# A change to a kernel

A Trainium2 kernel in Tile. Each change is traced through the code before it is run; then its result is given, and at the end why.

## The inputs

From the reference program:

~~~python
D_MODEL = 1024
BATCH = 1
SEQ = 256
DEPTH = 2
CHUNK = 64
D_FF = 4096
LN_EPS = 1e-5
NORM_EPS = 1e-6
H_A = 4
DK_A = 128
DV_A = 128
CONV_K = 4
A_QK = H_A * DK_A
A_V = H_A * DV_A
H_B = 4
D_B = 128
B_PREV = 8
REL_CLIP = 128
B_W = H_B * D_B
H_C = 8
HKV_C = 2
G_C = H_C // HKV_C
D_C = 64
WINDOW = 128
C_PREV = WINDOW // CHUNK
C_Q = H_C * D_C
C_KV = HKV_C * D_C
N_BRANCH = 3
IN_SPLITS = (A_QK, A_QK, A_V, H_A, H_A, A_V, B_W, B_W, B_W, C_Q, C_KV, C_KV)
D_IN = sum(IN_SPLITS)
kernel_name = 'hybrid_chunk_streaming_block'
_drawn_inputs = setup_inputs
def setup_inputs(seed: int = 0) -> dict:
    key = jax.random.key(seed)
    keys = list(jax.random.split(key, 32))
    f32 = jnp.float32
    L, D = DEPTH, D_MODEL
    sub_scale = (8.0 * DEPTH) ** -0.25
    def nrm(shape, scale):
        return jax.random.normal(keys.pop(), shape, f32) * scale
    def gain(shape):
        return 1.0 + nrm(shape, 0.02)
    x = nrm((BATCH, SEQ, D), 1.0)
    ln1_g = gain((L, D))
    ln1_b = nrm((L, D), 0.02)
    w_ff1_in = nrm((L, D, 2 * D_FF), D ** -0.5)
    w_ff1_out = nrm((L, D_FF, D), D_FF ** -0.5 * sub_scale)
    w_in = nrm((L, D, D_IN), D ** -0.5)
    b_in = nrm((L, D_IN), 0.02)
    conv_w = nrm((L, CONV_K, 2 * A_QK + A_V), CONV_K ** -0.5)
    a_log = jnp.log(jax.random.uniform(keys.pop(), (L, H_A), f32, 1.0, 16.0))
    dt = jnp.exp(jax.random.uniform(keys.pop(), (L, H_A), f32, math.log(1e-3), math.log(1e-1)))
    dt_bias = dt + jnp.log(-jnp.expm1(-dt))
    gdn_norm_g = gain((L, DV_A))
    rel_bias = nrm((L, H_B, CHUNK + REL_CLIP), 0.1)
    sinks = nrm((L, H_C), 0.5)
    w_gate = nrm((L, D, N_BRANCH * D), D ** -0.5)
    b_gate = nrm((L, N_BRANCH * D), 0.02)
    w_br_a = nrm((L, A_V, D), A_V ** -0.5 * sub_scale)
    w_br_b = nrm((L, B_W, D), B_W ** -0.5 * sub_scale)
    w_br_c = nrm((L, C_Q, D), C_Q ** -0.5 * sub_scale)
    w_out = nrm((L, D, D), D ** -0.5 * sub_scale)
    ln2_g = gain((L, D))
    ln2_b = nrm((L, D), 0.02)
    w_ff2_in = nrm((L, D, 2 * D_FF), D ** -0.5)
    w_ff2_out = nrm((L, D_FF, D), D_FF ** -0.5 * sub_scale)
    ln3_g = gain((L, D))
    ln3_b = nrm((L, D), 0.02)
    return {'x': x, 'ln1_g': ln1_g, 'ln1_b': ln1_b, 'w_ff1_in': w_ff1_in, 'w_ff1_out': w_ff1_out,
            'w_in': w_in, 'b_in': b_in, 'conv_w': conv_w, 'a_log': a_log, 'dt_bias': dt_bias,
            'gdn_norm_g': gdn_norm_g, 'rel_bias': rel_bias, 'sinks': sinks, 'w_gate': w_gate,
            'b_gate': b_gate, 'w_br_a': w_br_a, 'w_br_b': w_br_b, 'w_br_c': w_br_c, 'w_out': w_out,
            'ln2_g': ln2_g, 'ln2_b': ln2_b, 'w_ff2_in': w_ff2_in, 'w_ff2_out': w_ff2_out,
            'ln3_g': ln3_g, 'ln3_b': ln3_b}
def setup_inputs(seed=0):
    import zlib
    import numpy as np
    out = dict(_drawn_inputs(seed))
    spreads = {}
    factors = {'b_in': 8.0,
     'a_log': 3.836,
     'gdn_norm_g': 41.926,
     'rel_bias': 8.0,
     'sinks': 35.649,
     'b_gate': 8.0,
     'w_br_b': 2.682}
    for name, (base, spread) in spreads.items():
        noise = np.random.default_rng([zlib.crc32(name.encode()), seed]).standard_normal(out[name].shape)
        drawn = base * np.exp(spread * noise) if base else spread * noise
        out[name] = jnp.asarray(drawn.astype(out[name].dtype))
    for name, factor in factors.items():
        out[name] = (out[name] * factor).astype(out[name].dtype)
    return out
~~~

## The kernel

This version passes the check below.

~~~python
import numpy as np
import concourse.bacc as _bacc
import concourse.bass as bass
import concourse.tile as tile
from concourse import mybir
from concourse.bass_utils import run_bass_kernel_spmd
F32 = mybir.dt.float32
F32R = mybir.dt.float32r
AF = mybir.ActivationFunctionType
ALU = mybir.AluOpType
AX = mybir.AxisListType
L = 2
D = 1024
S = 256
DFF = 4096
CH = 64
ALPHA = (2.0 * L) ** 0.25
NG1 = 648
NG2 = 29
NG2P = 14
C_ID, C_SU, C_ON, C_INC, C_STR, C_LV, C_ABS, C_EYE = 0, 128, 256, 512, 576, 640, 768, 1152
NCONST = 1408
P_B2, P_BG, P_CW, P_NG = 0, 29, 53, 101
NPAR = 102
R_AL, R_DT, R_SK, R_B1 = 0, 4, 8, 16
NROW = 16 + NG1
def _constants():
    c = np.zeros((128, NCONST), np.float32)
    p = np.arange(128)
    same = (p[:, None] // CH) == (p[None, :] // CH)
    c[:, C_ID:C_ID + 128] = np.eye(128)
    c[:, C_SU:C_SU + 128] = same & (p[:, None] > p[None, :])
    c[0:64, C_ON:C_ON + 128] = 1.0
    c[64:128, C_ON + 128:C_ON + 256] = 1.0
    i = np.arange(CH)
    c[:, C_INC:C_INC + 64] = i[None, :] >= (p[:, None] % CH)
    c[:, C_STR:C_STR + 64] = i[None, :] > (p[:, None] % CH)
    for n, s in enumerate((16, 32)):
        r, q = p[:, None] % CH, i[None, :]
        m = (r // (2 * s) == q // (2 * s)) & ((r // s) % 2 == 0) & ((q // s) % 2 == 1)
        c[:, C_LV + 64 * n:C_LV + 64 * n + 64] = m
    k0 = np.arange(128)
    k1 = np.arange(256)
    for col, q, k in ((0, p, k0), (128, p + 128, k1)):
        dc = q[:, None] // CH - k[None, :] // CH
        d = np.abs(q[:, None] - k[None, :]).astype(np.float32)
        c[:, C_ABS + col:C_ABS + col + len(k)] = np.where((dc >= 0) & (dc <= 2), d, 1e30)
    c[:, C_EYE:C_EYE + 256] = np.eye(16).reshape(1, 256)
    return c
def _g2_columns():
    r = np.arange(128)
    t = []
    for h in range(4):
        t += [512 + 128 * h + r, 128 * h + r]
    t += [1024 + 128 * h + r for h in range(4)]
    t += [1544 + 128 * h + r for h in range(4)]
    for h in range(4):
        t += [2056 + 128 * h + r, 2568 + 128 * h + r]
    t += [4104 + r]
    for g in range(4):
        t += [3592 + ((r // 64) * 4 + g) * 64 + r % 64]
    return np.concatenate(t)
def _g1_columns():
    return np.concatenate([np.arange(1536, 1544), np.arange(4232, 4360), np.arange(3080, 3592)])
class Ring:
    def __init__(self, nc, pool):
        self.nc = nc
        self.pool = pool
    def tile(self, n=2048):
        return self.pool.tile([128, n], F32, tag="raw", name="raw")
    def half(self, raw, w, tags=("hi", "lo")):
        nc = self.nc
        hi = self.pool.tile([128, w], F32R, tag=tags[0], name="hi")
        lo = self.pool.tile([128, w], F32R, tag=tags[1], name="lo")
        nc.scalar.activation(out=hi, in_=raw, func=AF.Copy)
        nc.vector.tensor_tensor(out=lo, in0=raw, in1=hi.bitcast(F32), op=ALU.subtract)
        return hi, lo
    def chunk(self, src, n=2048, w=1024, tags=None):
        raw = self.tile(n)
        self.last = self.nc.sync.dma_start(out=raw, in_=src)
        return [self.half(raw[:, j * w:j * w + w], w, tags[j] if tags else ("hi", "lo")) for j in range(n // w)]
RING = ("hi", "lo")
EXTRA = (("kd", "vn"), ("oa", "vz"))
OTHER = (("ob0", "ob1"), ("oc0", "oc1"))
NLAST = 6
NFIRST = 3
TAIL = 1
class Build:
    def __init__(self, nc, tc, pool, psum, dram, a):
        self.nc, self.tc, self.pool, self.psum, self.a = nc, tc, pool, psum, a
        self.ring = Ring(nc, pool)
        self.con = pool.tile([128, NCONST], F32, name="con")
        self.nh = pool.tile([128, 16], F32, name="nh")
        nc.vector.memset(self.nh, -0.5)
        self.en = pool.tile([128, 8], F32, name="en")
        nc.vector.memset(self.en, float(np.e))
        self.dram = [dram.tile([128, 512], F32, tag=f"d{i}", name=f"d{i}") for i in range(3)]
        self.ident = self.con[:, C_ID:C_ID + 128]
        self.xh = pool.tile([128, 8, S], F32R, name="xh")
        self.xl = pool.tile([128, 8, S], F32R, name="xl")
        self.xs = [[x[:, k] for k in range(8)] for x in (self.xh, self.xl)]
        self.x = pool.tile([128, 2, D], F32, name="x")
    def tl(self, shape, tag, dt=F32):
        return self.pool.tile(shape, dt, tag=tag, name=tag)
    def ps(self, shape, tag):
        return self.psum.tile(shape, F32, tag=tag, name=tag)
    def split(self, hi, lo, src, scale=1.0):
        nc = self.nc
        nc.scalar.activation(out=hi, in_=src, func=AF.Copy, scale=scale)
        if scale == 1.0:
            nc.vector.tensor_tensor(out=lo, in0=src, in1=hi.bitcast(F32), op=ALU.subtract)
        else:
            nc.vector.scalar_tensor_tensor(out=lo, in0=src, scalar=scale, in1=hi.bitcast(F32), op0=ALU.mult, op1=ALU.subtract)
    def first(self, wi):
        nc = self.nc
        nc.scalar.activation(out=self.tl([128, 16], "pq"), in_=self.nh, func=AF.Silu)
        x0 = self.tl([128, 8, S], "kq")
        raw = [self.ring.tile() for j in range(2)]
        for k in range(8):
            j, c = k // 4, slice(k % 4 * 512, k % 4 * 512 + 512)
            nc.sync.dma_start(out=x0[:, k], in_=self.a["xT"][:, k])
            nc.sync.dma_start(out=raw[j][:, c], in_=wi[j][:, c])
        ps = [self.ps([128, S], "acc") for n in range(4)]
        hl = None
        for k in range(8):
            self.split(self.xh[:, k], self.xl[:, k], x0[:, k])
            if k % 2 == 0:
                hl = [self.tl([128, 2, 4, 128], n, F32R) for n in RING]
            c = slice(k % 4 * 512, k % 4 * 512 + 512)
            self.split(hl[0][:, k % 2], hl[1][:, k % 2], raw[k // 4][:, c].rearrange("p (n c) -> p n c", n=4))
            for n in range(4):
                self.mm3(ps[n], hl[0][:, k % 2, n], hl[1][:, k % 2, n], self.xh[:, k], self.xl[:, k], k == 0, k == 7)
        return ps
    def second(self):
        nc = self.nc
        nc.sync.dma_start(out=self.con, in_=self.a["con"])
        for t in range(2):
            nc.sync.dma_start(out=self.x[:, t], in_=self.a["x"][t * 128:(t + 1) * 128, :])
        self.residual()
    def third(self):
        nc = self.nc
        z = self.tl([128, 512], "sq")
        nc.vector.memset(z, 0.0)
        for i in (1, 2):
            nc.sync.dma_start(out=self.dram[i], in_=z)
    def residual(self):
        for t in range(2):
            self.nc.gpsimd.tensor_scalar(out=self.x[:, t], in0=self.x[:, t], scalar1=ALPHA, scalar2=None, op0=ALU.mult)
    def mm3(self, out, wh, wl, xh, xl, start, stop):
        mm = self.nc.tensor.matmul
        mm(out, wh, xh, start=start, stop=False)
        mm(out, wh, xl, start=False, stop=False)
        mm(out, wl, xh, start=False, stop=stop)
    def wide(self, out, w, xh, xl, nk):
        n = 0
        for hi, lo in w:
            for o in range(0, hi.shape[1], 128):
                ct, k = divmod(n, nk)
                self.mm3(out[:, ct], hi[:, o:o + 128], lo[:, o:o + 128], xh[k], xl[k], k == 0, k == nk - 1)
                n += 1
    def rows(self, acc, t, g, w, start, stop, hs=(0, 1)):
        mm = self.nc.tensor.matmul
        c = slice(t * 128, t * 128 + 128)
        n = acc[0].shape[1]
        for i, (x, y) in enumerate(((g[0], w[0]), (g[0], w[1]), (g[1], w[0]))):
            for h in hs:
                mm(acc[h], x[:, c], y[:, h * n:h * n + n], start=start and i == 0, stop=stop and i == 2)
    def finish(self, acc, gs, ws, scale, gb, last, start=False):
        n = len(ws)
        for t in range(2):
            for i in range(n - TAIL):
                self.rows(acc[t], t, gs[i], ws[i], start and i == 0, False)
            for h in range(2):
                for i in range(n - TAIL, n):
                    self.rows(acc[t], t, gs[i], ws[i], False, i == n - 1, (h,))
            self.norm(t, acc[t], scale, gb, last)
        if not last:
            self.residual()
    def ffn(self, wi, wo, lnp, first, last):
        nc = self.nc
        if not first:
            lng = self.load_ln(lnp)
        acc = None
        g = []
        def gate(gg, gate, up):
            s = self.tl(list(gg.shape), "cv")
            nc.scalar.activation(out=s, in_=gate, func=AF.Silu)
            nc.vector.tensor_tensor(out=gg, in0=s, in1=up, op=ALU.mult)
        n0 = 2 if first else NFIRST
        if first:
            ps = self.first(wi)
            for u in range(2):
                gg = self.tl([128, S], "th")
                gate(gg, ps[2 * u], ps[2 * u + 1])
                t = self.tl([128, 2, S], "g", F32R)
                self.split(t[:, 0], t[:, 1], gg)
                g.append((t[:, 0], t[:, 1]))
        else:
            tags = (OTHER + (RING,) * 4)[:2 * n0]
            ws, ps = [], []
            for u in range(n0):
                ws.append(self.ring.chunk(wi[u], tags=tags[2 * u:2 * u + 2]))
                ps.append(self.ps([128, 2, S], "acc" if u < 2 else "mm"))
                g.append(self.tl([128, 2, S], "g", F32R))
            for t in range(2):
                c = slice(t * 128, t * 128 + 128)
                for u in range(n0):
                    for k in range(8):
                        hi, lo = [w[:, (k % 4) * S:(k % 4) * S + S] for w in ws[u][k // 4]]
                        self.mm3r(ps[u][:, t], self.xs[0][k][:, c], self.xs[1][k][:, c], hi, lo, k == 0, k == 7)
                    gg = self.tl([128, 128], "th")
                    gate(gg, ps[u][:, t, 0:128], ps[u][:, t, 128:256])
                    tp = self.ps([128, 128], "sm")
                    nc.tensor.transpose(tp, gg, self.ident)
                    self.split(g[u][:, 0, c], g[u][:, 1, c], tp)
            g = [(t[:, 0], t[:, 1]) for t in g]
        for u in range(n0, 32):
            w = self.ring.chunk(wi[u])
            if first and u in (6, 8, 10):
                with self.tc.issue_after(self.ring.last.ins):
                    if u == 6:
                        self.second()
                    elif u == 8:
                        self.third()
                    else:
                        lng = self.load_ln(lnp, nc.sync)
            ps = self.ps([128, 2, S], "mm")
            self.wide(ps, w, self.xs[0], self.xs[1], 8)
            gg = self.tl([128, S], "th")
            gate(gg, ps[:, 0], ps[:, 1])
            t = self.tl([128, 2, S], "g", F32R)
            self.split(t[:, 0], t[:, 1], gg)
            g.append((t[:, 0], t[:, 1]))
            j = u // 2 - 1
            if u % 2 == 1 and u >= 3 and 2 * j < 32 - NLAST:
                if acc is None:
                    acc = [[self.ps([128, 512], "acc") for h in range(2)] for t in range(2)]
                for i, w in enumerate(self.ring.chunk(wo[j])):
                    for t in range(2):
                        self.rows(acc[t], t, g[2 * j + i], w, j == 0 and i == 0, False)
        tags = (EXTRA + (RING,) * 4)[:NLAST]
        ws = []
        for n in range(NLAST // 2):
            ws += self.ring.chunk(wo[16 - NLAST // 2 + n], tags=tags[2 * n:2 * n + 2])
        self.finish(acc, g[32 - NLAST:], ws, 0.5, lng, last)
    def mm3r(self, out, xh, xl, wh, wl, start, stop):
        mm = self.nc.tensor.matmul
        mm(out, xh, wh, start=start, stop=False)
        mm(out, xh, wl, start=False, stop=False)
        mm(out, xl, wh, start=False, stop=stop)
    def load_ln(self, lnp, q=None):
        gb = self.tl([128, 2, D], "kq")
        for i in range(2):
            (q or self.nc.gpsimd).dma_start(out=gb[:, i], in_=lnp[i].partition_broadcast(128))
        return gb
    def norm(self, t, acc, scale, gb, last):
        nc = self.nc
        y = self.x[:, t]
        st = self.tl([128, 2, 6], "st")
        hs = [slice(h * 512, h * 512 + 512) for h in range(2)]
        for h, c in enumerate(hs):
            nc.vector.scalar_tensor_tensor(out=y[:, c], in0=acc[h], scalar=scale, in1=y[:, c], op0=ALU.mult, op1=ALU.add)
            nc.vector.bn_stats(out=st[:, h], in_=y[:, c])
        mv = self.tl([128, 2], "mv")
        nc.vector.bn_aggr(out=mv, in_=st)
        ve = self.tl([128, 1], "ve")
        nc.vector.tensor_scalar(out=ve, in0=mv[:, 1:2], scalar1=1e-5, scalar2=None, op0=ALU.add)
        rs = self.tl([128, 1], "rs")
        nc.gpsimd.tensor_tensor(out=rs, in0=ve, in1=self.nh[:, 0:1], op=ALU.pow)
        for h, c in enumerate(hs):
            nc.vector.scalar_tensor_tensor(out=y[:, c], in0=y[:, c], scalar=mv[:, 0:1], in1=gb[:, 0, c], op0=ALU.subtract, op1=ALU.mult)
        for h, c in enumerate(hs):
            nc.vector.scalar_tensor_tensor(out=y[:, c], in0=y[:, c], scalar=rs, in1=gb[:, 1, c], op0=ALU.mult, op1=ALU.add)
            if last:
                nc.sync.dma_start(out=self.a["out"][t * 128:(t + 1) * 128, c], in_=y[:, c])
                continue
            tp = self.ps([128, 4, 128], "sm")
            for k in range(4):
                nc.tensor.transpose(tp[:, k], y[:, h * 512 + k * 128:h * 512 + k * 128 + 128], self.ident)
            k = slice(4 * h, 4 * h + 4)
            q = slice(t * 128, t * 128 + 128)
            self.split(self.xh[:, k, q], self.xl[:, k, q], tp)
    def pow(self, out, in_, n):
        self.nc.gpsimd.tensor_tensor(out=out, in0=in_, in1=self.nh[:, 0:n], op=ALU.pow)
    def diagonal(self, d, i):
        return bass.AP(d.tensor, d.offset + (i // 4) * 64 * 512 + (i % 4) * (16 * 512 + 16), [[64, 8], [512, 16], [1, 16]])
    def exp8(self, out, in_):
        self.nc.gpsimd.tensor_tensor(out=out, in0=self.en.rearrange("p (t h) -> p t h", t=2), in1=in_, op=ALU.pow)
    def mixer(self, l):
        nc, a = self.nc, self.a
        V, A, G, T = nc.vector, nc.scalar, nc.gpsimd, nc.tensor
        tl, ps, ring, con = self.tl, self.ps, self.ring, self.con
        xh, xl = self.xh, self.xl
        par = tl([128, NPAR], "par")
        q0 = nc.sync if l == 0 else G
        q0.dma_start(out=par, in_=a["par"][l])
        row = tl([128, NROW], "row")
        q0.dma_start(out=row, in_=a["row"][l].partition_broadcast(128))
        hbg = tl([128, 24], "hbg")
        V.tensor_scalar(out=hbg, in0=par[:, P_BG:P_BG + 24], scalar1=0.5, scalar2=None, op0=ALU.mult)
        b2 = par[:, P_B2:P_B2 + NG2]
        pg = [[ps([128, 324], "acc") for h in range(2)] for t in range(2)]
        ws = []
        tags = OTHER + (RING,) * 6
        for j in range(4):
            ws += ring.chunk(a["wg1"][l, j], 2 * NG1, NG1, tags[2 * j:2 * j + 2])
        for t, k in [(0, k) for k in range(7)] + [(1, 0), (0, 7)] + [(1, k) for k in range(1, 8)]:
            self.rows(pg[t], t, (xh[:, k], xl[:, k]), ws[k], k == 0, k == 7)
        g1 = tl([128, 2, NG1], "g1")
        for t in range(2):
            for h in range(2):
                w = slice(h * 324, h * 324 + 324)
                V.tensor_tensor(out=g1[:, t, w], in0=pg[t][h], in1=row[:, R_B1 + h * 324:R_B1 + h * 324 + 324], op=ALU.add)
        vb = g1[:, :, 136:648]
        vc = g1[:, :, 8:136]
        be = tl([128, 2, 4], "be")
        V.tensor_scalar(out=be, in0=g1[:, :, 0:4], scalar1=-1.0, scalar2=None, op0=ALU.mult)
        self.exp8(be, be)
        V.tensor_scalar(out=be, in0=be, scalar1=1.0, scalar2=None, op0=ALU.add)
        V.reciprocal(out=be, in_=be)
        xx = tl([128, 2, 4], "xx")
        V.tensor_tensor(out=xx, in0=g1[:, :, 4:8], in1=row[:, R_DT:R_DT + 4].unsqueeze(1).to_broadcast([128, 2, 4]), op=ALU.add)
        ee = tl([128, 2, 4], "ee")
        V.scalar_tensor_tensor(out=ee, in0=xx, scalar=-1.0, in1=xx, op0=ALU.mult, op1=ALU.min)
        self.exp8(ee, ee)
        sd = tl([128, 2, 4], "sd")
        V.tensor_scalar(out=sd, in0=ee, scalar1=2.0, scalar2=None, op0=ALU.add)
        V.reciprocal(out=sd, in_=sd)
        sv = tl([128, 2, 4], "sv")
        V.tensor_tensor(out=sv, in0=ee, in1=sd, op=ALU.mult)
        s2 = tl([128, 2, 4], "s2")
        V.tensor_tensor(out=s2, in0=sv, in1=sv, op=ALU.mult)
        lp = tl([128, 2, 4], "lp")
        V.tensor_scalar(out=lp, in0=s2, scalar1=1.0 / 15, scalar2=None, op0=ALU.mult)
        for n in (13, 11, 9, 7, 5, 3):
            V.scalar_tensor_tensor(out=lp, in0=lp, scalar=1.0 / n, in1=s2, op0=ALU.add, op1=ALU.mult)
        V.scalar_tensor_tensor(out=lp, in0=lp, scalar=1.0, in1=sv, op0=ALU.add, op1=ALU.mult)
        V.tensor_scalar(out=xx, in0=xx, scalar1=0.0, scalar2=None, op0=ALU.max)
        V.scalar_tensor_tensor(out=xx, in0=lp, scalar=2.0, in1=xx, op0=ALU.mult, op1=ALU.add)
        ea = tl([128, 4], "ea")
        G.tensor_tensor(out=ea, in0=self.en[:, 0:4], in1=row[:, R_AL:R_AL + 4], op=ALU.pow)
        gt = tl([128, 2, 4], "gt")
        V.scalar_tensor_tensor(out=gt, in0=xx, scalar=-1.0, in1=ea.unsqueeze(1).to_broadcast([128, 2, 4]), op0=ALU.mult, op1=ALU.mult)
        g8 = gt.rearrange("p t h -> p (t h)")
        def m64(c0):
            return con[:, c0:c0 + 64].unsqueeze(1).to_broadcast([128, 8, 64])
        gm = tl([128, 8, 64], "gm")
        V.tensor_tensor(out=gm, in0=g8.unsqueeze(2).to_broadcast([128, 8, 64]), in1=m64(C_INC), op=ALU.mult)
        pd = ps([128, 8, 64], "acc")
        T.matmul(pd, con[:, C_SU:C_SU + 128], gm, start=True, stop=True)
        de = tl([128, 8, 64], "dec")
        A.activation(out=de, in_=pd, func=AF.Exp)
        di = tl([128, 8, 64], "dec")
        V.tensor_tensor(out=di, in0=de, in1=m64(C_INC), op=ALU.mult)
        V.tensor_tensor(out=de, in0=de, in1=m64(C_STR), op=ALU.mult)
        psx = ps([128, 8], "acc")
        T.matmul(psx, con[:, C_SU:C_SU + 128], g8, start=True, stop=True)
        sfx = tl([128, 8], "sfx")
        A.activation(out=sfx, in_=psx, func=AF.Exp)
        eg = []
        egl = tl([128, 4, 4], "egl")
        for cc in range(2):
            pe = ps([128, 8, 64], "acc")
            T.matmul(pe, con[:, C_ON + 128 * cc:C_ON + 128 * cc + 128], gm, start=True, stop=True)
            e = tl([128, 2, 4, 64], "eg")
            A.activation(out=e, in_=pe.rearrange("p (t h) i -> p t h i", t=2), func=AF.Exp)
            eg.append(e)
            V.tensor_copy(out=egl.rearrange("p (t c) h -> p t c h", c=2)[:, :, cc], in_=e[:, :, :, 63])
        def proj(j):
            w = ring.chunk(a["wg2"][l, j])
            pj = ps([128, 2, S], "mm")
            self.wide(pj, w, self.xs[0], self.xs[1], 8)
            return pj
        def conv(pj, j, outs):
            for i in range(2):
                cin = tl([128, 3 + S], "cin")
                G.memset(cin[:, 0:3], 0.0)
                A.activation(out=cin[:, 3:], in_=pj[:, i], func=AF.Identity, bias=b2[:, 2 * j + i:2 * j + i + 1])
                cv = tl([128, S], "cv")
                w = par[:, P_CW + 4 * (2 * j + i):P_CW + 4 * (2 * j + i) + 4]
                A.activation(out=cv, in_=cin[:, 3:3 + S], func=AF.Copy, scale=w[:, 3:4])
                for q in (2, 1, 0):
                    V.scalar_tensor_tensor(out=cv, in0=cin[:, q:q + S], scalar=w[:, q:q + 1], in1=cv, op0=ALU.mult, op1=ALU.add)
                th = tl([128, S], "th")
                A.activation(out=th, in_=cv, func=AF.Tanh, scale=0.5)
                outs[i](th, cv)
        def put_kq(h, s):
            def put(th, cv):
                v = [x.rearrange("p (t c i) -> p t c i", t=2, c=2) for x in (th, cv)]
                for cc in range(2):
                    V.scalar_tensor_tensor(out=kq[:, h, :, cc, s ^ cc], in0=v[0][:, :, cc], scalar=1.0, in1=v[1][:, :, cc], op0=ALU.add, op1=ALU.mult)
            return put
        def put_v(vt, h):
            def put(th, cv):
                V.scalar_tensor_tensor(out=vt[:, h], in0=th, scalar=1.0, in1=cv, op0=ALU.add, op1=ALU.mult)
            return put
        def silu2(j):
            pj = proj(j)
            z2 = self.z2
            for i in range(2):
                zz = tl([128, S], "cv")
                A.activation(out=zz, in_=pj[:, i], func=AF.Identity, bias=b2[:, 2 * j + i:2 * j + i + 1])
                th = tl([128, S], "th")
                A.activation(out=th, in_=zz, func=AF.Tanh, scale=0.5)
                V.scalar_tensor_tensor(out=z2[:, 2 * (j - 6) + i], in0=th, scalar=1.0, in1=zz, op0=ALU.add, op1=ALU.mult)
        tt = (slice(0, 128), slice(128, 384))
        def softmax(s, sink):
            nm = tl([128, 2], "nm")
            sm = tl([128, 2], "sum")
            rs = tl([128, 2], "rsum")
            for t in range(2):
                V.tensor_reduce(out=nm[:, t:t + 1], in_=s[:, tt[t]], axis=AX.X, op=ALU.max, negate=True)
            if sink is not None:
                V.tensor_scalar(out=nm, in0=nm, scalar1=sink[1], scalar2=None, op0=ALU.min)
            for t in range(2):
                A.activation(out=s[:, tt[t]], in_=s[:, tt[t]], func=AF.Exp, bias=nm[:, t:t + 1], accum_out=sm[:, t:t + 1])
            if sink is not None:
                es = tl([128, 2], "es")
                A.activation(out=es, in_=nm, func=AF.Exp, bias=sink[0])
                V.tensor_tensor(out=sm, in0=sm, in1=es, op=ALU.add)
            V.reciprocal(out=rs, in_=sm)
            for t in range(2):
                V.tensor_scalar(out=s[:, tt[t]], in0=s[:, tt[t]], scalar1=rs[:, t:t + 1], scalar2=None, op0=ALU.mult)
            pt = ps([128, 3, 128], "sm")
            for i in range(3):
                T.transpose(pt[:, i], s[:, i * 128:i * 128 + 128], self.ident)
            pT = tl([128, 3, 128], "pT")
            A.activation(out=pT, in_=pt, func=AF.Copy)
            return pT.rearrange("p c i -> p (c i)")
        def scores(q, k):
            sc = ps([128, 384], "sm")
            T.matmul(sc[:, 0:128], q[:, 0:128], k[:, 0:128], start=True, stop=True)
            T.matmul(sc[:, 128:384], q[:, 128:256], k, start=True, stop=True)
            return sc
        def values(po, v, pT):
            T.matmul(po, v(0), pT[:, 0:256], start=True, stop=False, skip_group_check=True)
            T.matmul(po[:, 128:256], v(1), pT[:, 256:384], start=False, stop=True, skip_group_check=True)
        def keep(outs, n, po):
            if n % 2 == 0:
                outs.append(tl([128, 2, 2, S], outs[0] + str(n // 2), F32R))
            o = outs[-1][:, n % 2]
            self.split(o[:, 0], o[:, 1], po)
        def kept(outs):
            return [(o[:, i, 0], o[:, i, 1]) for o in outs[1:] for i in range(2)]
        obb, oc = ["ob"], ["oc"]
        def head_b(h):
            pj = proj(8 + h)
            qk = tl([128, 2, S], "qk")
            for i in range(2):
                A.activation(out=qk[:, i], in_=pj[:, i], func=AF.Identity, bias=b2[:, 16 + 2 * h + i:17 + 2 * h + i])
            s = tl([128, 384], "s")
            (q0 if h == 0 else G).dma_start(out=s, in_=a["rb"][l, h])
            sc = scores(qk[:, 0], qk[:, 1])
            V.scalar_tensor_tensor(out=s, in0=sc, scalar=128.0 ** -0.5, in1=s, op0=ALU.mult, op1=ALU.add)
            G.memset(s[0:64, 64:128], -1e30)
            G.memset(s[0:64, 320:384], -1e30)
            pT = softmax(s, None)
            po = ps([128, S], "sm")
            values(po, lambda t: vb[:, t, h * 128:h * 128 + 128], pT)
            keep(obb, h, po)
        kc = tl([128, S], "kc")
        nsk = tl([128, 8], "nsk")
        V.tensor_scalar(out=nsk, in0=row[:, R_SK:R_SK + 8], scalar1=-1.0, scalar2=None, op0=ALU.mult)
        def group_c(g, qc):
            pTs = []
            for kv in range(2):
                hd = kv * 4 + g
                r = slice(kv * 64, kv * 64 + 64)
                sc = scores(qc[r], kc[r])
                s = tl([128, 384], "s")
                V.scalar_tensor_tensor(out=s, in0=con[:, C_ABS:C_ABS + 384], scalar=-(2.0 ** -(hd + 1)), in1=sc, op0=ALU.mult, op1=ALU.add)
                pTs.append(softmax(s, (row[:, R_SK + hd:R_SK + hd + 1], nsk[:, hd:hd + 1])))
            po = ps([128, S], "sm")
            for j in range(2):
                for kv in range(2):
                    r = slice(kv * 64, kv * 64 + 64)
                    T.matmul(po[r, 128 * j:], vc[:, j, r], pTs[kv][:, 256 * j:256 + 128 * j], start=j == 0, stop=j == 1, skip_group_check=True)
            keep(oc, g, po)
        def proj_c(j):
            pj = proj(j) if j < 14 else None
            if j == 14:
                w = ring.chunk(a["wg2l"][l], 1024)
                pj = ps([128, 2, S], "mm")
                self.wide(pj, w, self.xs[0], self.xs[1], 8)
            qk = tl([128, 2, S], "qk")
            for i in range(1 if j == 14 else 2):
                n = 2 * j + i
                if n == 24:
                    A.activation(out=kc, in_=pj[:, 0], func=AF.Identity, bias=b2[:, 24:25])
                else:
                    V.tensor_scalar(out=qk[:, i], in0=pj[:, i], scalar1=b2[:, n:n + 1], scalar2=0.125, op0=ALU.add, op1=ALU.mult)
                    group_c(n - 25, qk[:, i])
        tg = {}
        def gates(b, j):
            w = ring.chunk(a["wgt"][l, b, j])
            pj = ps([128, 2, S], "mm")
            self.wide(pj, w, self.xs[0], self.xs[1], 8)
            t = tl([128, 2, S], "g")
            for q in range(2):
                ct = 8 * b + 2 * j + q
                A.activation(out=t[:, q], in_=pj[:, q], func=AF.Tanh, scale=0.5, bias=hbg[:, ct:ct + 1])
            tg[b, j] = t
        def branch(b, o):
            for j in range(2):
                for i, w in enumerate(ring.chunk(a["wbr"][l, b, j])):
                    pj = ps([128, 2, S], "mm")
                    self.wide(pj, [w], [x[0] for x in o], [x[1] for x in o], 4)
                    t = tg[b, 2 * j + i]
                    V.scalar_tensor_tensor(out=t, in0=t, scalar=1.0, in1=pj, op0=ALU.add, op1=ALU.mult)
                    if b != 1:
                        m = tg[1, 2 * j + i]
                        V.tensor_tensor(out=m, in0=m, in1=t, op=ALU.add)
        kq = tl([128, 4, 2, 2, 2, 64], "kq")
        pq = tl([128, 16], "pq")
        conv(proj(0), 0, [put_kq(0, 0), put_kq(0, 1)])
        gates(1, 0)
        head_b(0)
        conv(proj(1), 1, [put_kq(1, 0), put_kq(1, 1)])
        gates(1, 1)
        proj_c(12)
        conv(proj(2), 2, [put_kq(2, 0), put_kq(2, 1)])
        gates(1, 2)
        head_b(1)
        conv(proj(3), 3, [put_kq(3, 0), put_kq(3, 1)])
        gates(1, 3)
        kd = tl([128, 2, 4, 128], "kd")
        jk = tl([128, 128], "th")
        for c in range(4):
            t, cc = c // 2, c % 2
            r = slice(cc * 64, cc * 64 + 64)
            tp = ps([128, 4, 128], "acc")
            for h in range(4):
                T.transpose(tp[:, h], kq[:, h, t, cc].rearrange("p s i -> p (s i)"), self.ident)
            for h in range(4):
                A.activation(out=jk, in_=tp[:, h], func=AF.Square, accum_out=pq[:, c * 4 + h:c * 4 + h + 1])
            V.tensor_tensor(out=kd[r, t], in0=tp[r], in1=sfx[r, 4 * t:4 * t + 4].unsqueeze(2).to_broadcast([64, 4, 128]), op=ALU.mult)
        t16 = tl([128, 2, 2, 4], "t16")
        pqv = pq.rearrange("p (t c h) -> p t c h", t=2, c=2)
        for rr in range(2):
            r = slice(rr * 64, rr * 64 + 64)
            for s in range(2):
                V.tensor_scalar(out=t16[r, s], in0=pqv[r, :, rr ^ s], scalar1=4e-6, scalar2=None, op0=ALU.add)
        t16 = t16.rearrange("p s t h -> p (s t h)")
        r16 = tl([128, 16], "r16")
        self.pow(r16, t16, 16)
        be8 = be.rearrange("p t h -> p (t h)")
        cf = tl([128, 8], "cf")
        V.tensor_tensor(out=cf, in0=be8, in1=r16[:, 0:8], op=ALU.mult)
        V.tensor_tensor(out=cf, in0=cf, in1=r16[:, 0:8], op=ALU.mult)
        vs = tl([128, 8], "vs")
        V.scalar_tensor_tensor(out=vs, in0=t16[:, 0:8], scalar=0.5, in1=r16[:, 0:8], op0=ALU.mult, op1=ALU.mult)
        rq = tl([128, 8], "rq")
        V.tensor_scalar(out=rq, in0=r16[:, 8:16], scalar1=128.0 ** -0.5, scalar2=None, op0=ALU.mult)
        dc = de
        V.tensor_tensor(out=dc, in0=de, in1=cf.unsqueeze(2).to_broadcast([128, 8, 64]), op=ALU.mult)
        nn = tl([128, 8, 64], "nn")
        for t in range(2):
            pgr = ps([128, 4, 2, 64], "acc")
            for h in range(4):
                for cc in range(2):
                    T.matmul(pgr[cc * 64:cc * 64 + 64, h], kq[:, h, t, cc, cc], kq[:, h, t, cc], start=True, stop=True)
            m = slice(4 * t, 4 * t + 4)
            for cc in range(2):
                r = slice(cc * 64, cc * 64 + 64)
                V.tensor_tensor(out=di[r, m], in0=pgr[r, :, 1 - cc], in1=di[r, m], op=ALU.mult)
                V.tensor_tensor(out=nn[r, m], in0=pgr[r, :, cc], in1=dc[r, m], op=ALU.mult)
        for cc in range(2):
            for s in range(2):
                kv = kq[:, :, :, cc, s]
                G.tensor_tensor(out=kv, in0=kv, in1=eg[cc].rearrange("p t h i -> p h t i"), op=ALU.mult)
        vt = tl([128, 4, S], "vz")
        conv(proj(4), 4, [put_v(vt, 0), put_v(vt, 1)])
        gates(2, 0)
        conv(proj(5), 5, [put_v(vt, 2), put_v(vt, 3)])
        gates(2, 1)
        vn = tl([128, 2, 4, 128], "vn")
        for t in range(2):
            tp = ps([128, 4, 128], "acc")
            for h in range(4):
                T.transpose(tp[:, h], vt[:, h, t * 128:t * 128 + 128], self.ident)
            V.tensor_tensor(out=vn[:, t], in0=tp, in1=vs[:, 4 * t:4 * t + 4].unsqueeze(2).to_broadcast([128, 4, 128]), op=ALU.mult)
        def lv(n):
            o = tl([128, 8, 64], "lev")
            G.tensor_tensor(out=o, in0=nn, in1=m64(C_LV + 64 * n), op=ALU.mult)
            return o
        def blocks(lhsT, rhs):
            p = ps([128, 8, 64], "acc")
            for m in range(8):
                for cc in range(2):
                    r = slice(cc * 64, cc * 64 + 64)
                    T.matmul(p[r, m], lhsT[r, m], rhs[r, m], start=True, stop=True)
            return p
        d = self.dram
        G.dma_start(out=d[0], in_=nn.rearrange("p m i -> p (m i)"))
        nb = tl([64, 16, 16], "nb")
        qs = (nc.sync, G)
        for i in range(8):
            qs[i % 2].dma_start(out=nb[i * 8:i * 8 + 8], in_=self.diagonal(d[0], i))
        xb = tl([64, 16, 16], "xb")
        A.activation(out=xb.rearrange("p r c -> p (r c)"), in_=con[0:64, C_EYE:C_EYE + 256], func=AF.Copy)
        for k in range(15, 0, -1):
            w = 16 - k
            tb = tl([64, 16, 16], "tb")
            V.tensor_tensor(out=tb[:, 0:k, 0:w], in0=nb[:, 0:k, k:k + 1].to_broadcast([64, k, w]), in1=xb[:, k:k + 1, k:16].to_broadcast([64, k, w]), op=ALU.mult)
            V.tensor_tensor(out=xb[:, 0:k, k:16], in0=xb[:, 0:k, k:16], in1=tb[:, 0:k, 0:w], op=ALU.subtract)
        xt = tl([64, 16, 16], "nb")
        V.tensor_copy(out=xt, in_=xb.rearrange("p r c -> p c r"))
        inv = []
        for x, y in ((xb, d[1]), (xt, d[2])):
            for i in range(8):
                qs[i % 2].dma_start(out=self.diagonal(y, i), in_=x[i * 8:i * 8 + 8])
            u = tl([128, 8, 64], "sq")
            G.dma_start(out=u.rearrange("p m i -> p (m i)"), in_=y)
            inv.append(u)
        uc, tc_ = inv
        for n in range(2):
            p2 = blocks(lv(n), tc_)
            pc = tl([128, 8, 64], "eg")
            A.activation(out=pc, in_=p2, func=AF.Copy)
            pu = blocks(pc, uc)
            if n == 0:
                pt = blocks(uc, pc)
                V.tensor_tensor(out=tc_, in0=tc_, in1=pt, op=ALU.subtract)
            V.tensor_tensor(out=uc, in0=uc, in1=pu, op=ALU.subtract)
        ob = tl([128, 2, 4, 128], "oa")
        st = tl([128, 4, 128], "eg")
        for c in range(4):
            t, cc = c // 2, c % 2
            kr = slice(cc * 64, cc * 64 + 64)
            qr = slice(64 - cc * 64, 128 - cc * 64)
            for gr in range(2):
                hs = slice(2 * gr, 2 * gr + 2)
                ms = slice(4 * t + 2 * gr, 4 * t + 2 * gr + 2)
                po = ps([128, 2, 128], "acc")
                if c > 0:
                    for i in range(2):
                        h = 2 * gr + i
                        T.matmul(po[:, i], kq[:, h, t, cc], st[:, h], start=i == 0, stop=False, skip_group_check=True)
                    V.tensor_tensor(out=vn[kr, t, hs], in0=vn[kr, t, hs], in1=po[kr], op=ALU.subtract)
                pz = ps([128, 2, 128], "acc")
                for i in range(2):
                    T.matmul(pz[kr, i], uc[kr, 4 * t + 2 * gr + i], vn[kr, t, 2 * gr + i], start=True, stop=True)
                vv = tl([128, 2, 128], "vv")
                V.tensor_tensor(out=vv[kr], in0=pz[kr], in1=cf[kr, ms].unsqueeze(2).to_broadcast([64, 2, 128]), op=ALU.mult)
                if c < 3:
                    pS = ps([128, 2, 128], "acc")
                    for i in range(2):
                        T.matmul(pS[:, i], kd[kr, t, 2 * gr + i], vv[kr, i], start=True, stop=True)
                    if c == 0:
                        V.tensor_copy(out=st[:, hs], in_=pS)
                    else:
                        V.tensor_tensor(out=st[:, hs], in0=st[:, hs], in1=egl[:, c, hs].unsqueeze(2).to_broadcast([128, 2, 128]), op=ALU.mult)
                        V.tensor_tensor(out=st[:, hs], in0=st[:, hs], in1=pS, op=ALU.add)
                for i in range(2):
                    T.matmul(po[qr, i], di[kr, 4 * t + 2 * gr + i], vv[kr, i], start=c == 0, stop=True, skip_group_check=True)
                V.tensor_tensor(out=ob[qr, t, hs], in0=po[qr], in1=rq[qr, ms].unsqueeze(2).to_broadcast([64, 2, 128]), op=ALU.mult)
        z2 = self.z2 = tl([128, 4, S], "vz")
        proj_c(13)
        gates(2, 2)
        head_b(2)
        gates(2, 3)
        proj_c(14)
        gates(0, 0)
        head_b(3)
        gates(0, 1)
        silu2(6)
        gates(0, 2)
        silu2(7)
        gates(0, 3)
        hng = tl([128, 1], "hng")
        V.tensor_scalar(out=hng, in0=par[:, P_NG:P_NG + 1], scalar1=0.5, scalar2=None, op0=ALU.mult)
        oa = tl([128, 2, 4, S], "kq", F32R)
        ss = tl([128, 8], "ss")
        for t in range(2):
            jk = tl([128, 128], "th")
            for h in range(4):
                A.activation(out=jk, in_=ob[:, t, h], func=AF.Square, accum_out=ss[:, 4 * t + h:4 * t + h + 1])
            m = slice(4 * t, 4 * t + 4)
            V.tensor_scalar(out=ss[:, m], in0=ss[:, m], scalar1=1.0 / 128, scalar2=1e-6, op0=ALU.mult, op1=ALU.add)
            rr = tl([128, 4], "rr")
            self.pow(rr, ss[:, m], 4)
            V.tensor_tensor(out=ob[:, t], in0=ob[:, t], in1=rr.unsqueeze(2).to_broadcast([128, 4, 128]), op=ALU.mult)
            tp = ps([128, 4, 2, 64], "acc")
            for h in range(4):
                T.transpose(tp[:, h].rearrange("p c i -> p (c i)"), ob[:, t, h], self.ident)
            og = tl([128, 4, 128], "gm")
            for cc in range(2):
                V.scalar_tensor_tensor(out=og[:, :, cc * 64:cc * 64 + 64], in0=tp[:, :, 1 - cc], scalar=hng,
                                       in1=z2[:, :, t * 128 + cc * 64:t * 128 + cc * 64 + 64], op0=ALU.mult, op1=ALU.mult)
            c = slice(t * 128, t * 128 + 128)
            self.split(oa[:, 0, :, c], oa[:, 1, :, c], og)
        branch(1, kept(obb))
        branch(2, kept(oc))
        branch(0, [(oa[:, 0, h], oa[:, 1, h]) for h in range(4)])
        mh = []
        for j in range(4):
            for q in range(2):
                m = tl([128, 2, S], "g", F32R)
                self.split(m[:, 0], m[:, 1], tg[1, j][:, q], 0.5)
                mh.append((m[:, 0], m[:, 1]))
        gb = self.load_ln(a["ln"][l, 1])
        acc = [[ps([128, 512], "acc") for h in range(2)] for t in range(2)]
        ws = []
        tags = (RING,) * (8 - NLAST) + EXTRA + (RING,) * 4
        for j in range(4):
            ws += ring.chunk(a["wout"][l, j], tags=tags[2 * j:2 * j + 2])
        for k in range(8 - NLAST):
            for t in range(2):
                self.rows(acc[t], t, mh[k], ws[k], k == 0, False)
        self.finish(acc, mh[8 - NLAST:], ws[8 - NLAST:], 1.0, gb, False)
BUFS = dict(raw=3, hi=5, lo=5, g=12, dec=2, eg=2, cin=2, cv=2, th=2, sq=2, s=2, pT=2, qk=2, vv=2, lev=1,
            st=2, mv=2, ve=2, rs=2, nm=4, sum=4, rsum=4, es=4)
class Pool:
    def __init__(self, pool, bufs):
        self.pool, self.bufs = pool, bufs
    def tile(self, shape, dt, tag=None, name=None):
        tag = tag or name
        return self.pool.tile(shape, dt, tag=tag, name=name, bufs=self.bufs.get(tag, 1))
def emit(tc, nc, a):
    with tc.tile_pool(name="sb", bufs=1) as sb, tc.tile_pool(name="ps", bufs=1, space=bass.MemoryType.PSUM) as pp, \
            tc.tile_pool(name="dr", bufs=1, space=bass.MemoryType.DRAM) as dr:
        b = Build(nc, tc, Pool(sb, BUFS), Pool(pp, dict(acc=4, mm=2, sm=2)), dr, a)
        for l in range(L):
            b.ffn(a["w1i"][l], a["w1o"][l], a["ln"][l, 0], l == 0, False)
            b.mixer(l)
            b.ffn(a["w2i"][l], a["w2o"][l], a["ln"][l, 2], False, l == L - 1)
def _layout(v):
    f = {k: np.asarray(x, dtype=None) for k, x in v.items()}
    c = np.ascontiguousarray
    o = {}
    o["con"] = _constants()
    x = f["x"].reshape(S, D)
    o["x"] = c(x)
    o["xT"] = c(x.reshape(S, 8, 128).transpose(2, 1, 0))
    for n in (1, 2):
        w = f[f"w_ff{n}_in"].reshape(L, 8, 128, 2, 32, 128)
        wi = c(w.transpose(0, 4, 2, 3, 1, 5)).reshape(L, 32, 128, 2048)
        wf = c(w.transpose(0, 4, 2, 1, 3, 5)).reshape(L, 32, 128, 2048)
        for l in range(L):
            if n == 2 or l > 0:
                wi[l, :NFIRST] = wf[l, :NFIRST]
            else:
                wi[0, :2] = wf[0, :2].reshape(2, 128, 2, 4, 256).transpose(2, 1, 3, 0, 4).reshape(2, 128, 2048)
        o[f"w{n}i"] = wi
        w = f[f"w_ff{n}_out"].reshape(L, 16, 2, 128, D)
        o[f"w{n}o"] = c(w.transpose(0, 1, 3, 2, 4)).reshape(L, 16, 128, 2048)
    c2, c1 = _g2_columns(), _g1_columns()
    w = f["w_in"][:, :, c2].reshape(L, 8, 128, NG2, 128).transpose(0, 3, 2, 1, 4)
    o["wg2"] = c(w[:, :28].reshape(L, NG2P, 2, 128, 1024).transpose(0, 1, 3, 2, 4)).reshape(L, NG2P, 128, 2048)
    o["wg2l"] = c(w[:, 28]).reshape(L, 128, 1024)
    w = f["w_in"][:, :, c1].reshape(L, 4, 2, 128, NG1)
    o["wg1"] = c(w.transpose(0, 1, 3, 2, 4)).reshape(L, 4, 128, 2 * NG1)
    w = f["w_gate"].reshape(L, 8, 128, 3, 4, 2, 128)
    o["wgt"] = c(w.transpose(0, 3, 4, 2, 5, 1, 6)).reshape(L, 3, 4, 128, 2048)
    wc = f["w_br_c"].reshape(L, 2, 4, 64, D).transpose(0, 2, 1, 3, 4).reshape(L, 512, D)
    w = np.stack([f["w_br_a"], f["w_br_b"], wc], 1).reshape(L, 3, 4, 128, 2, 4, 128)
    o["wbr"] = c(w.transpose(0, 1, 4, 3, 5, 2, 6)).reshape(L, 3, 2, 128, 2048)
    w = f["w_out"].reshape(L, 4, 2, 128, D)
    o["wout"] = c(w.transpose(0, 1, 3, 2, 4)).reshape(L, 4, 128, 2048)
    par = np.concatenate([
        f["b_in"][:, c2].reshape(L, NG2, 128).transpose(0, 2, 1),
        f["b_gate"].reshape(L, 24, 128).transpose(0, 2, 1),
        f["conv_w"][:, :, np.concatenate([c2[:1024], c2[1024:1536]])].reshape(L, 4, 12, 128).transpose(0, 3, 2, 1).reshape(L, 128, 48),
        f["gdn_norm_g"].reshape(L, 128, 1)], 2)
    o["par"] = c(par)
    o["row"] = c(np.concatenate([f["a_log"], f["dt_bias"], f["sinks"], f["b_in"][:, c1]], 1))
    p = np.arange(128)
    idx = np.concatenate([np.clip(p[:, None] - np.arange(128)[None, :], -63, 128) + 63,
                          np.clip(p[:, None] + 128 - np.arange(256)[None, :], -63, 128) + 63], 1)
    o["rb"] = c(f["rel_bias"][:, :, idx])
    o["ln"] = c(np.stack([np.stack([f[f"ln{n}_g"], f[f"ln{n}_b"]], 1) for n in (1, 2, 3)], 1))
    return o
def kernel(**inputs):
    arrays = _layout(inputs)
    nc = _bacc.Bacc("TRN2", target_bir_lowering=False, num_devices=1)
    a = {k: nc.dram_tensor(k, v.shape, F32, kind="ExternalInput").ap() for k, v in arrays.items()}
    a["out"] = nc.dram_tensor("out", (S, D), F32, kind="ExternalOutput").ap()
    with tile.TileContext(nc, schedule_with_timeline_sim=True) as tc:
        emit(tc, nc, a)
    r = run_bass_kernel_spmd(nc, [arrays], core_ids=[0])
    return r.results[0]["out"].reshape(1, S, D)
~~~

## The check

Each version is built for the chip and then run in the instruction-level simulator with its race detector on. The run must end, and the outputs must be finite and agree with the reference within bounds. A version can fail by a data race, a semaphore race, a deadlock, NaN or inf, wrong values, a read of memory that it has not written, or a refusal by the build. The simulator fills memory that was never written with NaN and refuses most reads of bytes that still belong to an earlier tile. Tile gives a tile its slot at its first write; tiles of one tag take their slots in the order in which the code first writes them, while other ready work may be reordered; a deadlock over slots is found when the kernel is built.

## Change 1, to the kernel above

~~~diff
--- before.py
+++ after.py
@@ -82,7 +82,7 @@
 RING = ("hi", "lo")
 EXTRA = (("kd", "vn"), ("oa", "vz"))
 OTHER = (("ob0", "ob1"), ("oc0", "oc1"))
-NLAST = 6
+NLAST = 8
 NFIRST = 3
 TAIL = 1
 class Build:
~~~

### Trace

1. The diff has one hunk: `NLAST = 6` becomes `NLAST = 8`. It is read in `ffn` (the bound `2 * j < 32 - NLAST`, the `tags` slice, the `ws` loop and `g[32 - NLAST:]`) and in `mixer` (the `tags` prefix, the loop `for k in range(8 - NLAST)`, and the slices given to `finish`). Tags touched are `raw`, `hi`, `lo`, `kd`, `vn`, `oa`, `vz`, `g` and the PSUM tag `acc`.

2. `ffn` coverage. The in-loop guard is now `2 * j < 24`, so j = 0..11 run at u = 3, 5, ..., 25 and consume g[0..23]. The tail loads `wo[16 - 4 + n]` for n = 0..3, which is wo[12..15], eight half tiles against g[24..31]. No block is missed or doubled. `acc` is created at u = 3, and its first matmul has `j == 0 and i == 0` true, so the group is opened there. The `ffn` sums stay right.

3. `ffn` tags. `(EXTRA + (RING,) * 4)[:8]` has only six entries. Does the fourth trip index past the end? At n = 3 the slice `tags[6:8]` is `()`, and `tags[j] if tags else ("hi", "lo")` takes the default for an empty tuple. No index error arises.

4. Ring slots. The tail now has two EXTRA pairs and six RING pairs, with `hi=5, lo=5`. ws[7] needs the slot of ws[2], which is released only after row group t = 1 reads ws[2]; in code that comes after t = 0 reads ws[7]. Does this lock? The t = 1 products for i = 0..6 go to another bank pair and do not depend on ws[7], so they are ready work and may be issued first. The mixer's `pg` phase already has that shape: OTHER holds ws[0..1], six RING tiles follow, and (0, 7) precedes (1, 2), the last reader of ws[2]. One difference remains in `mixer`: `pg[1]` gets its first write before (0, 7), while the new tail first writes acc[1] after t = 0. Slot order in `acc` is still acc[0] then acc[1], so this does not by itself close a cycle. Some deadlock risk remains.

5. `g` slots. At most eight gate tiles wait for the tail, plus those in flight, under twelve slots. In the mixer, eight `mh` tiles take slots freed by tg[0, *] and tg[2, *] after the branches, and their number is unchanged.

6. `mixer` tail tags. `(RING,) * 0 + EXTRA + (RING,) * 4` again has six entries. Trip j = 0 takes EXTRA, j = 1 and 2 take RING, and j = 3 takes the default. The `oa` and `vz` tags are last read while `og` and its transposes are formed, so that pair of EXTRA only waits for those.

7. `mixer` accumulation flags. Before, k = 0 and 1 ran `self.rows(acc[t], t, mh[k], ws[k], k == 0, False)`, which opened all four groups. Now `range(8 - NLAST)` is `range(0)` and that call never runs. Who sets start instead? The call is `self.finish(acc, mh[0:], ws[0:], 1.0, gb, False)`, and the signature ends `last, start=False`. Inside, `start and i == 0` is False for every i, and the tail passes False outright. So none of the 24 matmuls into each acc[t][h] carries start=True.

8. What the banks hold. The `acc` slots were last used by the two `tp` tiles of the `oa` stage (512 fp32 columns each, by fp32 transpose) and by `po`, `pz` or `pS` tiles of the state loop. The Trainium skill's PSUM page says a matmul without `first_mm` adds where the written bit is set and overwrites where it is clear, and that the other engines' reads and writes do not change the bits. Nothing clears the bits left by those earlier groups, so `wout` products add onto transposed `ob` values and on state-loop columns whose bits remain set.

9. Effect. `norm` adds acc to the residual at scale 1.0 before the layer norm. The stale terms are finite and differ by column and token, so normalising does not remove them. It happens in both layers and reaches `out`.

10. Weighing. Six RING tiles in five slots are a possible deadlock, with a precedent against it. The lost start is certain on every schedule. By the written bits the sum is finite and wrong; a group check or a stale-bytes refusal could report the same fault earlier, but the printed lines do not fix how either treats an accumulating write. The forecast is wrong values from the mixer's output projection.

Verdict before the run: it gives wrong values (chance of passing: 4 in 100).

### Result

The version read memory that it had not written, or went out of bounds.

~~~text
RuntimeError: Attempt to read data for psum tensor acc_6037 (id: 159) accessed memory that's potentially conflicting with
  - acc_4586 (line 718, 
~~~

## Trying a fix

Step 7 found it: in `mixer`, no `wout` product carries start. The refused read is of `acc_6037`, likely one of those accumulators; `acc_4586`, with line 718, is the conflicting tile. The message is cut after that. The repair must open each group at its first product.

~~~diff
--- before.py
+++ after.py
@@ -708,5 +708,5 @@
             for t in range(2):
                 self.rows(acc[t], t, mh[k], ws[k], k == 0, False)
-        self.finish(acc, mh[8 - NLAST:], ws[8 - NLAST:], 1.0, gb, False)
+        self.finish(acc, mh[8 - NLAST:], ws[8 - NLAST:], 1.0, gb, False, start=NLAST == 8)
 BUFS = dict(raw=3, hi=5, lo=5, g=12, dec=2, eg=2, cin=2, cv=2, th=2, sq=2, s=2, pT=2, qk=2, vv=2, lev=1,
             st=2, mv=2, ve=2, rs=2, nm=4, sum=4, rsum=4, es=4)
~~~

With `start=NLAST == 8`, trip i = 0 of `finish` opens both halves for each t, and later products accumulate. The `ffn` call keeps its default, since its groups open at u = 3. No tile, tag or matmul is added. The build already reached the simulator with six ring tiles over five slots, so a deadlock is unlikely. What remains is a fault hidden behind the refused read, which weighs little. Chance of passing: 93 in 100.

The patched version passed the check.

The patched version passed the check; it was not run on a chip. The run confirms that a start flag on each group's first product ends the refusal, and that all eight `mixer` tiles can stay in `finish`. The patch cures the fault, adds no wait of its own and gives up nothing of the change. It does not show which matmul was refused first. Counted from the hunk, line 718 is the `return self.pool.tile(...)` line of `Pool`, through which all `acc` tiles are made, so it does not tell which stage made `acc_4586`.

## Why change 1 failed

A matmul without start may add to what its destination holds, so the simulator's refusal of a read of bytes that still belong to an earlier tile can fall on it. Before the change, `range(8 - NLAST)` made two trips, and `k == 0` set start in all four groups ahead of `finish`.

A chip would likely be harmed too, though that was not run: where stale written bits remain set, the first products would add to old data, as step 8 argues.

The trace in hindsight. Step 7 found the cause and its count of 24 holds. The forecast in step 10 and the verdict went wrong: they put wrong values first, though step 10 named a stale-bytes refusal as possible. The check as printed says the simulator "refuses most reads of bytes that still belong to an earlier tile". A start=False matmul into a fresh `acc` tile, in a tag of four slots with earlier users, may add to such bytes, and it precedes any output comparison. The printed check does not say in so many words that such a matmul counts as a read, but this made a refusal the likelier report, and the message together with the patched run bears it out.

Step 4 left the deadlock open as a risk. The patched version keeps six RING tiles over five slots in both tails and passes, so that order builds and runs.

To carry over. When a constant sets the trip count of the loop that carries start=True, check that the count stays above zero or that the group's first matmul carries start elsewhere. If no start remains and nothing else has written the new tile, expect the simulator to refuse an accumulating matmul into a reused PSUM slot before any value is compared.
